# A change to a kernel

A Trainium2 kernel in raw Bass. Each change is traced through the code before it is run; then its result is given, and at the end why.

## The inputs

From the reference program:

~~~python
D_MODEL = 1024
BATCH = 1
SEQ = 1024
DEPTH = 2
GRID_W = 64
CTX_LEN = 256
N_MIXERS = 2
D_INNER = D_MODEL
HEAD_DIM = 64
N_HEADS = D_INNER // HEAD_DIM
N_FGROUPS = 8
FGROUP_DIM = D_INNER // N_FGROUPS
LORA_DECAY = 64
LORA_ICLR = 64
LORA_VRES = 32
N_DIR = 2
N_TSHIFT = 6
N_FOURIER = (DEPTH + 1) // 2
N_RWKV = DEPTH // 2
RMS_EPS = 1e-6
GN_EPS = 64e-5
kernel_name = "fnet_rwkv7_sandwich_adaln_prefix_trunk"
_drawn_inputs = setup_inputs
def setup_inputs(seed: int = 0) -> dict:
    key = jax.random.key(seed)
    ks = iter(jax.random.split(key, 40))
    nrm = lambda shape, s: jax.random.normal(next(ks), shape, jnp.float32) * s
    nv = max(N_RWKV - 1, 0)
    return {
        "x": nrm((BATCH, SEQ, D_MODEL), 1.0),
        "c": nrm((BATCH, D_MODEL), 1.0),
        "ctx": nrm((BATCH, CTX_LEN, D_MODEL), 1.0),
        "c_ctx": nrm((D_MODEL,), 1.0),
        "mod_w": nrm((DEPTH, D_MODEL, 3 * D_MODEL), D_MODEL ** -0.5),
        "mod_b": nrm((DEPTH, 3 * D_MODEL), 0.02),
        "norm_pre": 1.0 + nrm((DEPTH, D_MODEL), 0.05),
        "norm_post": 1.0 + nrm((DEPTH, D_MODEL), 0.05),
        "f_w_in": nrm((N_FOURIER, D_MODEL, 2 * D_INNER), D_MODEL ** -0.5),
        "f_w_mix": nrm((N_FOURIER, N_FGROUPS, FGROUP_DIM, FGROUP_DIM), FGROUP_DIM ** -0.5),
        "f_b_mix": nrm((N_FOURIER, D_INNER), 0.02),
        "f_w_out": nrm((N_FOURIER, D_INNER, D_MODEL), D_INNER ** -0.5),
        "r_mu": jax.random.uniform(next(ks), (N_RWKV, N_TSHIFT, D_MODEL), jnp.float32),
        "r_w_in": nrm((N_RWKV, 4, D_MODEL, D_INNER), D_MODEL ** -0.5),
        "r_w0": jax.random.uniform(next(ks), (N_RWKV, N_DIR, D_INNER), jnp.float32, minval=-3.0, maxval=0.5),
        "r_w1": nrm((N_RWKV, N_DIR, D_MODEL, LORA_DECAY), D_MODEL ** -0.5),
        "r_w2": nrm((N_RWKV, N_DIR, LORA_DECAY, D_INNER), 0.5 * LORA_DECAY ** -0.5),
        "r_a0": nrm((N_RWKV, N_DIR, D_INNER), 0.5),
        "r_a1": nrm((N_RWKV, N_DIR, D_MODEL, LORA_ICLR), D_MODEL ** -0.5),
        "r_a2": nrm((N_RWKV, N_DIR, LORA_ICLR, D_INNER), LORA_ICLR ** -0.5),
        "r_v0": nrm((nv, D_INNER), 0.5),
        "r_v1": nrm((nv, D_MODEL, LORA_VRES), D_MODEL ** -0.5),
        "r_v2": nrm((nv, LORA_VRES, D_INNER), LORA_VRES ** -0.5),
        "r_k_k": 1.0 + nrm((N_RWKV, D_INNER), 0.1),
        "r_k_a": 1.0 + nrm((N_RWKV, D_INNER), 0.1),
        "r_r_k": nrm((N_RWKV, N_HEADS, HEAD_DIM), 0.1),
        "r_ln_w": 1.0 + nrm((N_RWKV, D_INNER), 0.05),
        "r_ln_b": nrm((N_RWKV, D_INNER), 0.01),
        "r_w_out": nrm((N_RWKV, D_INNER, D_MODEL), D_INNER ** -0.5),
    }
def setup_inputs(seed=0):
    import zlib
    import numpy as np
    out = dict(_drawn_inputs(seed))
    spreads = {}
    factors = {'f_b_mix': 3.676, 'r_ln_w': 2.852, 'r_ln_b': 40.768}
    for name, (base, spread) in spreads.items():
        noise = np.random.default_rng([zlib.crc32(name.encode()), seed]).standard_normal(out[name].shape)
        drawn = base * np.exp(spread * noise) if base else spread * noise
        out[name] = __import__('jax').numpy.asarray(drawn.astype(out[name].dtype))
    for name, factor in factors.items():
        out[name] = (out[name] * factor).astype(out[name].dtype)
    return out
~~~

## The kernel

This version passes the check below. Parts that the changes do not touch are left out, as marked.

~~~python
from contextlib import ExitStack
import numpy as np
import concourse.bass as bass
from concourse import mybir
F32 = mybir.dt.float32
I32 = mybir.dt.int32
AX = mybir.AxisListType.X
ALU = mybir.AluOpType
ACT = mybir.ActivationFunctionType
P = 128
D = 1024
KT = D // P
# ... lines 13 to 17 left out
NDIR = 2
CH = 128
NCH = T // CH
# ... lines 21 to 37 left out
def build(nc, A):
    es = ExitStack()
    with es:
# ... lines 41 to 61 left out
        ps = es.enter_context(nc.psum_tensor("ps", [P, 8, 512], F32))
# ... lines 63 to 108 left out
        with ExitStack() as ph:
# ... lines 110 to 151 left out
            with nc.Block() as block:
# ... lines 153 to 327 left out
                def _(pe):
# ... lines 329 to 364 left out
                    def time_parts(bank, first, tab, mid=False):
                        n = tab.shape[2]
                        for q in range(2):
                            mm = pe.matmul(ps[:, bank, 0:n], ab[:, first + q, :], tab[:, q, :], start=q == 0, stop=q == 1 and not mid)
# ... lines 369 to 617 left out
        with ExitStack() as ph:
# ... lines 619 to 626 left out
            sa = [unit(3 + 2 * u, 2).rearrange("p (d t) -> p d t", d=NDIR) for u in range(2)]
            ksum = fo[:, 2, 1, 0:LAT]
            sw, vo = [fo[:, 0], fo[:, 1]], sa
# ... lines 630 to 672 left out
            with nc.Block() as block:
# ... lines 674 to 906 left out
                def _(act):
                    def up_sigmoid(e, b):
# ... lines 909 to 919 left out
                        for d in range(NDIR):
                            act.activation((sw, sa)[m][j % 2][:, d, a:a + n], ps[:, 6 + d, 0:n], ACT.Sigmoid,
# ... lines 922 to 936 left out
                    def factor(j):
# ... lines 938 to 940 left out
                        for d in range(NDIR):
                            act.activation(fo[:, 0, d], sa[j % 2][:, d], ACT.Identity, scale=vcol("k_a", j), bias=kam[:, j:j + 1]).then_inc(am_ready, 1)
# ... lines 943 to 1040 left out
                def _(v):
# ... lines 1042 to 1049 left out
                    def k_tile(j):
                        n = [0]
                        def count(ins):
                            n[0] += 1
                            ins.then_inc(kk_steps, 1)
# ... lines 1055 to 1070 left out
                        for d in range(NDIR):
                            count(v.scalar_tensor_tensor(fo[:, 1, d], fo[:, 2, 0], -1.0, sa[j % 2][:, d], ALU.mult, ALU.mult))
# ... lines 1073 to 1220 left out
        first = (load_tile, both_ways, head_sums, centre, squares, square_sums, deviation, inverse, by_deviation)
        scan(nc, es, sem, ps, A, fe_d, v_d, y_d, wl, first)
# ... lines 1223 to 1298 left out
                    def out_squares(n):
                        act.wait_ge(o_mm, n + 1)
                        if n >= 2:
                            act.wait_ge(res, n - 1)
                        sum_squares(act, t1[n % 2][:], oband(n), ss[:, n:n + 1]).then_inc(o_ss, 1)
                        act.wait_ge(o_ss, n + 1)
                        act.activation(rs[:, n:n + 1], ss[:, n:n + 1], ACT.Sqrt, scale=1.0 / D, bias=eps[:, 0:1]).then_inc(o_root, 1)
                    affine(0)
                    spread(1)
                    act.wait_ge(pb_mm, 1)
                    for b in range(2):
                        act.activation(pb[:, b * 512:b * 512 + 512], ps[:, 2 + b, :], ACT.Copy).then_inc(pb_out, 1)
                    for n in range(NL + 1):
                        if n:
                            out_squares(n - 1)
                        if n + 1 < NL:
                            affine(n + 1)
                        if n + 2 < NL:
                            spread(n + 2)
                @block.gpsimd
                def _(g):
                    post_diag(g, 1, 0, pd[:], pd_ready)
                    for n, t in enumerate(ORDER):
                        g.wait_ge(o_used, n + 1)
                        if n == 0:
                            g.wait_ge(x_in, 16)
                        g.tensor_tensor(x1[:, t], t1[n % 2][:], x1[:, t], ALU.add).then_inc(res, 1)
                @block.vector
                def _(v):
                    def means(n):
                        if n >= 2:
                            v.wait_ge(y_in[n % 2], n // 2 * 16)
                            v.wait_ge(turn_mm, (n - 1) * 2)
                        both_ways(v, n).then_inc(y_sum, 1)
                        v.wait_ge(y_sum, n)
                        head_sums(v, n).then_inc(summed, 1)
                        v.wait_ge(summed, n)
                        centre(v, n).then_inc(centred, 1)
                    def norm(n):
                        v.wait_ge(sq_ready, n)
                        square_sums(v, n).then_inc(sq_sum, 1)
                        v.wait_ge(root, n)
                        inverse(v, n).then_inc(inv, 1)
                        v.wait_ge(inv, n)
                        by_deviation(v, n).then_inc(normed, 1)
                    def gate(n):
                        r = n % 2
                        for i in two:
                            half = slice(i * 4, i * 4 + 4)
                            v.wait_ge(turned, n * KT + i * 4 + 4)
                            if n >= 2:
                                v.wait_ge(b_in[r], n // 2 * 16)
                            v.tensor_tensor(gl[r][:, half], gl[r][:, half], bi[r][:, half], ALU.add).then_inc(biased, 1)
                            v.wait_ge(biased, n * 2 + i + 1)
                            if n >= 2:
                                v.wait_ge(g_in[r], n // 2 * 16)
                            v.tensor_tensor(gl[r][:, half], gl[r][:, half], gi[r][:, half], ALU.mult).then_inc(gated, 1)
                    def out(n):
                        v.wait_ge(o_root, n + 1)
                        v.reciprocal(rs[:, n:n + 1], rs[:, n:n + 1]).then_inc(o_inv, 1)
                        v.wait_ge(o_inv, n + 1)
                        if n == 0:
                            v.wait_ge(pb_out, 2)
                        v.scalar_tensor_tensor(t1[n % 2][:], oband(n), rs[:, n:n + 1], pb[:], ALU.mult, ALU.mult).then_inc(o_used, 1)
                    means(1)
                    gate(0)
                    norm(1)
                    for n in range(NL + 1):
                        if n:
                            out(n - 1)
                        if n + 1 < NL:
                            gate(n + 1)
                        if n + 2 < NL:
                            means(n + 2)
                            norm(n + 2)
CK = 64
LEVELS = (2, 4, 8, 16, 32)
NMASK = 256 + 128 * len(LEVELS)
SETS = 5
PA = {"g0": 1, "g1": 2, "t2": 3, "m2": 4, "t4": 5}
# ... lines 1379 to 1385 stand in the diff
       "dve_first": [len(DA)] * NCH, "dve_second": [len(DB)] * NCH, "two": [2] * NCH, "four": [4] * NCH,
       "operands": [5, 5] + [6] * (NCH - 2), "rmask": LAT_ONLY(1), "y": LAT_ONLY(2),
       "state": [2] * (NCH - 1) + [1], "scaled": [4] * (NCH - 1) + [2]}
def count(per, j, cc, i):
    n = PER[per]
    full, rest = divmod(cc, NCH)
    return j * sum(n) + (full * sum(n) + sum(n[:rest]) + i)
def mirror(cc):
    c = cc % NCH
    return cc - c + (1 - c if c < 2 else NCH + 1 - c)
def scan(nc, es, sem, ps, A, fe_d, v_d, y_d, w_last, first):
    load_tile, both_ways, head_sums, centre, squares, square_sums, deviation, inverse, by_deviation = first
    ph = es.enter_context(ExitStack())
    def sb(name, shape, dt=F32):
        return ph.enter_context(nc.sbuf_tensor(name, shape, dt))
    two = range(2)
    B4 = 2 * NDIR
    own = lambda h: slice(h * HD, (h + 1) * HD)
    other = lambda h: own(1 - h)
    tab = sb("scan_tab", [P, 576])
    ident, strict, incl, restart = tab[:, 0:64], tab[:, 64:192], tab[:, 192:448], tab[:, 448:576]
    maskf = sb("mask_in", [P, NMASK])
    mask = sb("mask", [P, NMASK], I32)
    F = [sb(f"feat{s}", [P, 1792]) for s in two]
    cum = [sb(f"cum{s}", [P, B4, CK]) for s in two]
    E1 = [sb(f"decay{l}", [P, 272]) for l in range(SETS)]
    E3 = [sb(f"growth{s}", [P, B4, CK]) for s in two]
    bk = [sb(f"bk{s}", [P, B4, 2, CK]) for s in two]
    ar = [sb(f"ar{l}", [P, B4, 4, CK]) for l in range(SETS)]
    RBK, BKt, Q, Z = ([sb(f"{n}{l}", [P, 2, B4, CK]) for l in range(SETS)] for n in ("RBK", "BKt", "Q", "Z"))
    AT, MT1, MT = ([sb(f"{n}{s}", [P, B4, CK]) for s in two] for n in ("AT", "MT1_", "MT"))
    M_cols = [sb(f"M{s}", [P, B4 * CK + CK]) for s in two]
    TT_cols = {k: [sb(f"TT{k}_{s}", [P, B4 * CK + 2 * k]) for s in two] for k in LEVELS}
    blocks = lambda t: t[:, 0:B4 * CK].rearrange("p (b t) -> p b t", b=B4)
    M, TT = [blocks(t) for t in M_cols], {k: [blocks(t) for t in TT_cols[k]] for k in LEVELS}
    Rs = [sb(f"R{s}", [P, NDIR, CK]) for s in two]
    SP = sb("SP", [P, NDIR, CK])
    Y = [sb(f"Y{s}", [P, B4, CK]) for s in two]
    wl_in = sem("w_last_in")
    y0_in, y0_sum, y0_means, y0_centred, y0_sq, y0_sq_sum, y0_root, y0_inv = (sem(n) for n in (
        "tile0_in", "tile0_sum", "tile0_means", "tile0_centred", "tile0_sq", "tile0_sq_sum", "tile0_root", "tile0_inv"))
    y1_in, y0_normed = sem("tile1_in"), sem("tile0_normed")
    tab_in, msk = sem("scan_tab_in"), sem("mask_ready")
    ld_f, ld_v, y_st = [sem(f"feat_in{s}") for s in two], [sem(f"v_in{l}") for l in range(SETS)], [sem(f"y_stored{s}") for s in two]
    cum_ready, exp_ready, op_ready, sp_ready = sem("cum_ready"), sem("exp_ready"), sem("operands_ready"), sem("sp_ready")
    pa, pb, pr, psa, pst, py = (sem(n) for n in ("pe_first", "pe_second", "pe_r", "pe_sa", "pe_state", "pe_y"))
    aa, ab, ard, asa, ay = (sem(n) for n in ("act_first", "act_second", "act_r", "act_sa", "act_y"))
    da, db, drm, dst = (sem(n) for n in ("dve_first", "dve_second", "dve_rmask", "dve_state"))
    NMSK = 5 + 2 * 6
    is_lat = lambda cc: cc % NCH >= 2
    par = lambda cc: cc % 2
    lng = lambda cc: cc % SETS
    flat = lambda t: t.rearrange("p b t -> p (b t)")
    d4 = lambda a: a.rearrange("p (d b) t -> p d b t", d=2)
    def ge(eng, s, v):
        if v > 0:
            eng.wait_ge(s, v)
    def chunk_done(eng, j, cc):
        if is_lat(cc):
            ge(eng, py, count("y", j, cc, 2))
        else:
            ge(eng, pst, count("state", j, cc, 2))
    def turn(sub, t):
        return t[:, 0:4:3] if sub == 0 else t[:, 1:3]
    def gp(h, d, b):
        return ps[:, 2 * h + d, b * 256:(b + 1) * 256].rearrange("p (c t) -> p c t", c=4)
    def gcol(rows, banks, c):
        return ps[rows, banks, :].rearrange("p e (b c t) -> p e b c t", b=2, c=4)[:, :, :, c, :]
    lev = lambda bank: ps[:, bank, 0:256].rearrange("p (b t) -> p b t", b=B4)
    def changed(t, k):
        by_dir = t[:, 0:B4 * CK + 2 * k].rearrange("p (d x) -> p d x", d=2)[:, :, 0:2 * CK]
        return by_dir.rearrange("p d (i y) -> p d i y", y=2 * k)[:, :, :, 0:k]
    def runs(t, k):
        return t.rearrange("p (d i x) -> p d i x", d=2, x=k)
    def x_cols(t):
        return t.rearrange("p b (h x) -> p (b h) x", h=2)[:, 1:7].rearrange("p (d h) x -> p d h x", d=2)[:, :, 0:3:2]
    seq = lambda bank: ps[:, bank, 0:128].rearrange("p (d t) -> p d t", d=2)
    def decays(cc, rows, lo, ds):
        return E1[lng(cc)][rows, lo:lo + 2 * ds].rearrange("p (d x) -> p d x", d=2)
    def before(cc, rows):
# ... lines 1466 to 1473 left out
    with nc.Block() as block:
        @block.sync
        def _(sp):
            sp.dma_start(tab[:], A["stab"]).then_inc(tab_in, 16)
            sp.dma_start(maskf[:], A["smask"]).then_inc(tab_in, 16)
            def load_f(j, cc):
                s = par(cc)
# ... lines 1481 to 1494 left out
            def store_y(j, c):
                s = par(c)
# ... lines 1497 to 1499 left out
                        a = j * P + h * HD
                        sp.dma_start(y_d[cc - 2, :, d, a:a + HD].rearrange("(b t) v -> t b v", b=2), Y[s][own(h), 2 * d:2 * d + 2, :]).then_inc(y_st[s], 16)
            def period(j, c, ahead):
                if c + 4 >= 0 and (ahead or c + 4 < NCH):
                    load_f(j, c + 4)
                if c + 3 >= 0 and (ahead or c + 3 < NCH):
                    load_v(j, c + 3)
                if c >= 0 and is_lat(c):
                    store_y(j, c)
            for j in range(KT):
                for c in range(0 if j else -4, NCH):
                    period(j, c, j < KT - 1)
                    if j == KT - 1 and c == NCH - 3:
                        sp.wait_ge(y_st[0], KT * 256 - 64)
                        sp.wait_ge(y_st[1], KT * 256 - 128)
                        load_tile(sp, 0, y0_in, y0_in, y0_in)
                        load_tile(sp, 1, y1_in, y1_in, y1_in)
                if j == 0:
                    sp.dma_start(w_last[:], A["rwout"]).then_inc(wl_in, 16)
            sp.wait_ge(wl_in, 16)
            sp.wait_ge(y1_in, 48)
            for s in two:
                sp.wait_ge(y_st[s], KT * 4 * 64)
        @block.gpsimd
        def _(g):
            g.wait_ge(tab_in, 32)
            for l in range(SETS):
                g.memset(E1[l][:], 1.0).then_inc(msk, 1)
            for s in two:
                for e in [MT1[s]] + [TT[k][s] for k in LEVELS]:
                    g.tensor_copy(e[:], ident.unsqueeze(1).broadcast_to([P, B4, CK])).then_inc(msk, 1)
            def state_scaled(j, c, sub):
                l = lng(c)
                g.wait_ge(dst, count("four", j, c, 2 * sub) + 2)
                for h in two:
                    if h == 1 and sub == 0:
                        g.wait_ge(op_ready, count("operands", j, c + 3, 0) if j < KT - 1 else min(count("operands", j, c + 3, 0), count("operands", KT, 0, 0)))
                    g.tensor_tensor(SP[own(h)], turn(sub, Q[l][own(h), h]),
                                    pend_turn(c, own(h), sub).unsqueeze(2).broadcast_to([HD, NDIR, CK]),
                                    ALU.mult).then_inc(sp_ready, 1)
            def operands(j, cc):
                s, l = par(cc), lng(cc)
                every = slice(0, P)
                fe = lambda rows, lo, x: F[s][rows, lo:lo + 2 * x].rearrange("p (d x) -> p d x", d=2)[:, :, 0:P].rearrange("p d (b t) -> p d b t", b=2)
                g.wait_ge(exp_ready, count("two", j, cc, 2))
                if j or cc >= 3:
                    g.wait_ge(sp_ready, count("scaled", j, cc - 3, 4 if cc % NCH != 2 else 2))
                ge(g, pa, count("first", j, cc - 2, PA["g1"]))
                for slot, lo in ((0, 128), (1, 0)):
                    g.tensor_tensor(d4(bk[s][:, :, slot, :]), fe(every, lo, 768), d4(E3[s][:]), ALU.mult).then_inc(op_ready, 1)
                chunk_done(g, j, cc - SETS)
                for d in range(NDIR):
                    g.tensor_tensor(ar[l][:, 2 * d:2 * d + 2, 0::3, :], fe(every, 384, 256)[:, d].unsqueeze(2).broadcast_to([P, 2, 2, CK]),
                                    before(cc, every)[:, d].unsqueeze(2).broadcast_to([P, 2, 2, CK]), ALU.mult).then_inc(op_ready, 1)
                g.tensor_tensor(d4(ar[l][:, :, 2, :]), d4(ident.unsqueeze(1).broadcast_to([P, B4, CK])),
                                pend(cc, every).unsqueeze(3).broadcast_to([P, 2, 2, CK]), ALU.mult).then_inc(op_ready, 1)
                if is_lat(cc):
                    g.tensor_tensor(d4(ar[l][:, :, 1, :]), fe(every, 512, 640), upto(cc, every), ALU.mult).then_inc(op_ready, 1)
            def period(j, c, ahead):
                if c >= 0:
                    state_scaled(j, c, 0)
                    if c < NCH - 1:
                        state_scaled(j, c, 1)
                if ahead or c + 3 < NCH:
                    operands(j, c + 3)
            for j in range(KT):
                for c in range(0 if j else -3, NCH):
                    period(j, c, j < KT - 1)
        @block.scalar
        def _(act):
            act.wait_ge(msk, NMSK)
            def exps(j, cc):
                s, l = par(cc), lng(cc)
                act.wait_ge(cum_ready, count("two", j, cc, 2))
                chunk_done(act, j, cc - SETS)
                act.activation(E1[l][:, 0:264].rearrange("p (b y) -> p b y", y=66)[:, :, 1:CK + 1], cum[s][:], ACT.Exp, scale=-DECAY).then_inc(exp_ready, 1)
                ge(act, op_ready, count("operands", j, cc - 2, 2))
                act.activation(E3[s][:], cum[s][:], ACT.Exp, scale=DECAY).then_inc(exp_ready, 1)
            def first_at(j, cc):
                act.wait_ge(pa, count("first", j, cc, PA["g1"]))
# ... lines 1580 to 1586 stand in the diff
                act.activation(changed(M_cols[par(cc)], 2), changed(ps[:, 4, :], 2), ACT.Copy).then_inc(aa, 1)
            def second(j, cc, name):
                act.wait_ge(pb, count("second", j, cc, PB["mt32" if name == "xt" else name]))
                if name == "xt":
                    act.activation(x_cols(MT[par(cc)]), x_cols(lev(5)), ACT.Copy).then_inc(ab, 1)
                else:
                    k = int(name[1:])
                    act.activation(changed(M_cols[par(cc)], k), changed(ps[:, 5, :], k), ACT.Copy).then_inc(ab, 1)
            def r(j, c, sub):
                act.wait_ge(pr, count("two", j, c, sub + 1))
                act.activation(Rs[sub][:], seq(6), ACT.Copy).then_inc(ard, 1)
            def sa(j, c, sub):
                act.wait_ge(psa, count("two", j, c, sub + 1))
                for h in two:
                    act.activation(turn(sub, Z[lng(c)][own(h), h]), seq(7)[own(h)], ACT.Copy).then_inc(asa, 1)
            def y(j, c, sub):
                if sub == 0:
                    ge(act, y_st[par(c)], j * 256 + (c - 2) // 2 * 64)
                act.wait_ge(py, count("y", j, c, sub + 1))
                act.activation(turn(sub, Y[par(c)]), seq(7), ACT.Copy).then_inc(ay, 1)
            def period(j, c, ahead):
                A_, B_, Q_ = c + 2 >= 0 and (ahead or c + 2 < NCH), c + 1 >= 0 and (ahead or c + 1 < NCH), c >= 0
                if B_:
                    second(j, c + 1, "m4")
                if Q_:
                    r(j, c, 0)
                if ahead or c + 3 < NCH:
                    exps(j, c + 3)
                if Q_:
                    sa(j, c, 0)
                if A_:
                    first_at(j, c + 2)
                if B_:
                    second(j, c + 1, "m8")
                if A_:
                    first_bk(j, c + 2)
                if Q_ and is_lat(c):
                    y(j, c, 0)
                if Q_:
                    r(j, c, 1)
                    sa(j, c, 1)
                if B_:
                    second(j, c + 1, "m16")
                if Q_ and is_lat(c):
                    y(j, c, 1)
                if A_:
                    first_m2(j, c + 2)
                if B_:
                    second(j, c + 1, "xt")
            for j in range(KT):
                for c in range(0 if j else -3, NCH):
                    period(j, c, j < KT - 1)
            act.wait_ge(y0_centred, 1)
            squares(act, 0).then_inc(y0_sq, 1)
            act.wait_ge(y0_sq_sum, 1)
            deviation(act, 0).then_inc(y0_root, 1)
        @block.vector
        def _(v):
            v.wait_ge(tab_in, 32)
            v.wait_ge(msk, NMSK)
            v.tensor_copy(mask[:], maskf[:]).then_inc(msk, 1)
            for h in two:
                v.memset(turn(0, Q[0][own(h), h]), 0.0).then_inc(dst, 1)
            v.wait_ge(msk, NMSK + 1)
            def masked(k, cc, bank):
                lo = 256 + LEVELS.index(k) * 128
                return v.copy_predicated(changed(TT_cols[k][par(cc)], k), runs(mask[:, lo:lo + 128], k), changed(ps[:, bank, :], k))
            def cums(j, cc):
                s = par(cc)
                v.wait_ge(ld_f[s], j * 288 + (cc // NCH * 288 + 32 + cc % NCH // 2 * 64))
# ... lines 1657 to 1666 stand in the diff
                l = lng(cc)
                v.wait_ge(pa, count("first", j, cc, PA["g1"]))
                for h in two:
                    o = other(h)
                    v.tensor_tensor(d4(ar[l][o, :, 3 * h, :]), gcol(o, slice(2 * h, 2 * h + 2), 3 * h),
                                    strict[o].rearrange("p (d t) -> p d t", d=2).unsqueeze(2).broadcast_to([HD, 2, 2, CK]), ALU.mult).then_inc(da, 1)
            def first_r(j, cc):
                v.wait_ge(aa, count("act_first", j, cc, AA["bk"]))
                v.tensor_tensor(RBK[lng(cc)][:].rearrange("p h (d b) t -> p (h d) b t", b=2), gcol(slice(0, P), slice(0, 4), 1),
                                incl.rearrange("p (e t) -> p e t", e=4).unsqueeze(2).broadcast_to([P, 4, 2, CK]), ALU.mult).then_inc(drm, 1)
            def first_t(j, cc, k):
                v.wait_ge(pa, count("first", j, cc, PA[f"t{k}"]))
                masked(k, cc, 4).then_inc(da, 1)
            def first_mt2(j, cc):
                v.wait_ge(aa, count("act_first", j, cc, AA["m2"]))
                v.transpose(flat(MT[par(cc)][:]), flat(M[par(cc)])).then_inc(da, 1)
            def second_t(j, cc, k):
                v.wait_ge(pb, count("second", j, cc, PB[f"t{k}"]))
                masked(k, cc, 5).then_inc(db, 1)
            def second_mt(j, cc, k):
                v.wait_ge(ab, count("act_second", j, cc, AB[f"m{k}"]))
                v.transpose(flat(MT[par(cc)][:]), flat(M[par(cc)])).then_inc(db, 1)
            def state(j, c, sub):
                l = lng(c + sub)
                if c == NCH - 1 and sub == 1:
                    for h in two:
                        v.memset(turn(0, Q[l][own(h), h]), 0.0).then_inc(dst, 1)
                    return
                v.wait_ge(sp_ready, count("scaled", j, c, 2 * sub + 2))
                v.wait_ge(pst, count("state", j, c, sub + 1))
                for h in two:
                    v.tensor_tensor(turn(1 - sub, Q[l][own(h), h]), seq(6)[own(h)], SP[own(h)], ALU.add).then_inc(dst, 1)
            def period(j, c, ahead):
                A_, B_, Q_ = c + 2 >= 0 and (ahead or c + 2 < NCH), c + 1 >= 0 and (ahead or c + 1 < NCH), c >= 0
                if ahead or c + 3 < NCH:
                    cums(j, c + 3)
                if B_:
# ... lines 1704 to 1719 stand in the diff
                if Q_:
                    state(j, c, 1)
                if A_:
                    if is_lat(c + 2):
                        first_r(j, c + 2)
                    first_mt2(j, c + 2)
                if B_:
                    second_t(j, c + 1, 32)
                if A_:
                    first_t(j, c + 2, 4)
            for j in range(KT):
                for c in range(0 if j else -3, NCH):
                    period(j, c, j < KT - 1)
            v.wait_ge(y0_in, 48)
            both_ways(v, 0).then_inc(y0_sum, 1)
            v.wait_ge(y0_sum, 1)
            head_sums(v, 0).then_inc(y0_means, 1)
            v.wait_ge(y0_means, 1)
            centre(v, 0).then_inc(y0_centred, 1)
            v.wait_ge(y0_sq, 1)
            square_sums(v, 0).then_inc(y0_sq_sum, 1)
            v.wait_ge(y0_root, 1)
            inverse(v, 0).then_inc(y0_inv, 1)
            v.wait_ge(y0_inv, 1)
            by_deviation(v, 0).then_inc(y0_normed, 1)
            v.wait_ge(y0_normed, 1)
        @block.tensor
        def _(pe):
            pairs = [(d, h) for d in range(NDIR) for h in two]
            def products(j, cc, d):
                s, l = par(cc), lng(cc)
                if d == 0:
                    pe.wait_ge(op_ready, count("operands", j, cc + 1, 0))
                    ge(pe, aa, count("act_first", j, cc - 1, AA["bk"]))
                    ge(pe, da, count("dve_first", j, cc - 1, DA["ak1"]))
                    ge(pe, drm, count("rmask", j, cc, 0))
                cols = [slice(h, h + 3) if is_lat(cc) else slice(2 * h, 3 + h, 2 - h) for h in two]
                for b in two:
                    for h in two:
                        o = own(h)
                        mm = pe.matmul(gp(h, d, b)[:, cols[h], :], bk[s][o, 2 * d + b, :, :], ar[l][o, 2 * d + b, cols[h], :], start=True, stop=True)
                mm.then_inc(pa, 1)
            def level(out, L, R, done):
                for b in range(B4):
                    for h in two:
                        o = own(h)
                        mm = pe.matmul(out[o, b, :], L[o, b, :], R[o, b, :], start=True, stop=True)
                mm.then_inc(done, 1)
            def t2(j, cc):
                s = par(cc)
                pe.wait_ge(da, count("dve_first", j, cc, DA["m1"]))
                ge(pe, da, count("dve_first", j, cc - 1, DA["t4"]))
                level(lev(4), AT[s], M[s], pa)
            def m2(j, cc):
                s = par(cc)
                pe.wait_ge(da, count("dve_first", j, cc, DA["t2"]))
                level(lev(4), MT1[s], TT[2][s], pa)
            def t4(j, cc):
                s = par(cc)
                pe.wait_ge(aa, count("act_first", j, cc, AA["m2"]))
                level(lev(4), AT[s], M[s], pa)
            def m4(j, cc):
                s = par(cc)
                pe.wait_ge(da, count("dve_first", j, cc, DA["t4"]))
                ge(pe, ab, count("act_second", j, cc - 1, AB["xt"]))
                level(lev(5), MT[s], TT[4][s], pb)
            def t(j, cc, k):
                s = par(cc)
                pe.wait_ge(ab, count("act_second", j, cc, AB[f"m{k // 2}"]))
                level(lev(5), AT[s], M[s], pb)
            def m(j, cc, k):
                s = par(cc)
                pe.wait_ge(db, count("dve_second", j, cc, DB[f"t{k}"]))
                level(lev(5), MT[s], TT[k][s], pb)
            def mt32(j, cc):
                s = par(cc)
                pe.wait_ge(db, count("dve_second", j, cc, DB["t32"]))
                level(lev(5), TT[32][s], MT[s], pb)
            def at(sub, d):
                return 2 * d + (sub if d == 0 else 1 - sub)
            def r(j, c, sub):
                l = lng(c)
                pe.wait_ge(dst, count("four", j, c, 2 * sub) + 2)
                if sub == 0:
                    pe.wait_ge(ld_v[l], j * 256 + 128 + c // SETS * 128)
                    pe.wait_ge(da, count("dve_first", j, c, DA["ak1"]))
                for d, h in pairs:
                    mm = pe.matmul(seq(6)[own(h), d, :], ar[l][:, at(sub, d), 3 * h, :], Q[l][:, h, at(sub, d), :], start=True, stop=True)
                mm.then_inc(pr, 1)
            def sa(j, c, sub):
                pe.wait_ge(ard, count("two", j, c, sub + 1))
                if sub == 0:
                    pe.wait_ge(ab, count("act_second", j, c, AB["xt"]))
                ge(pe, ay, count("y", j, c, sub if is_lat(c) else 0))
                for d, h in pairs:
                    o = own(h)
                    mm = pe.matmul(seq(7)[o, d, :], MT[par(c)][o, at(sub, d), :], Rs[sub][o, d, :], start=True, stop=True)
                mm.then_inc(psa, 1)
            def state(j, c, sub):
                l = lng(c)
                if not is_lat(c):
                    pe.wait_ge(asa, count("four", j, c, 2 * sub + 2))
                if c == NCH - 1 and sub == 1:
                    return
                for d, h in pairs:
                    mm = pe.matmul(seq(6)[own(h), d, :], BKt[l][:, h, at(sub, d), :], Z[l][:, h, at(sub, d), :], start=True, stop=True)
                mm.then_inc(pst, 1)
            def y_state(j, c, sub):
                l = lng(c)
                pe.wait_ge(asa, count("four", j, c, 2 * sub + 2))
                if sub == 0:
                    pe.wait_ge(drm, count("rmask", j, c, 1))
                for d, h in pairs:
                    o = own(h)
                    pe.matmul(seq(7)[o, d, :], ar[l][o, at(sub, d), 1, :], Q[l][o, h, at(sub, d), :], start=d == 0, stop=False, skip_group_check=True)
            def y(j, c, sub):
                l = lng(c)
                for d, h in pairs:
                    mm = pe.matmul(seq(7)[own(h), d, :], RBK[l][:, h, at(sub, d), :], Z[l][:, h, at(sub, d), :], start=False, stop=True, skip_group_check=True)
                mm.then_inc(py, 1)
            def period(j, c, ahead):
                A_, B_, Q_ = c + 2 >= 0 and (ahead or c + 2 < NCH), c + 1 >= 0 and (ahead or c + 1 < NCH), c >= 0
                a, b = c + 2, c + 1
                lat = Q_ and is_lat(c)
                if Q_:
                    r(j, c, 0)
                if B_:
                    m4(j, b)
                if A_:
                    products(j, a, 0)
                if B_:
                    t(j, b, 8)
                if Q_:
                    sa(j, c, 0)
                if A_:
                    products(j, a, 1)
                if B_:
                    m(j, b, 8)
                if lat:
                    y_state(j, c, 0)
                if Q_:
# ... lines 1861 to 1874 stand in the diff
                    y_state(j, c, 1)
                if Q_:
                    state(j, c, 1)
                if lat:
                    y(j, c, 1)
                if A_:
                    m2(j, a)
                if B_:
                    t(j, b, 32)
                if A_:
                    t4(j, a)
                if B_:
                    mt32(j, b)
            pe.wait_ge(tab_in, 32)
            for j in range(KT):
                for c in range(0 if j else -2, NCH):
                    period(j, c, j < KT - 1)
    ph.close()
def kernel(x, c, ctx, c_ctx, mod_w, mod_b, norm_pre, norm_post, f_w_in, f_w_mix, f_b_mix, f_w_out,
           r_mu, r_w_in, r_w0, r_w1, r_w2, r_a0, r_a1, r_a2, r_v0, r_v1, r_v2,
           r_k_k, r_k_a, r_r_k, r_ln_w, r_ln_b, r_w_out):
    import concourse.bacc as bacc
    from concourse.bass_utils import run_bass_kernel_spmd
    n = lambda a: np.asarray(a)
    cols = lambda a: n(a).reshape(-1, P).T
    slabs = lambda w, e: np.ascontiguousarray(n(w).reshape(KT, P, e, P).transpose(2, 1, 0, 3))
    rows_of = lambda w: np.ascontiguousarray(w.reshape(KT, P, D).transpose(1, 0, 2))
    vec = np.ascontiguousarray(np.concatenate([cols(a) for a in (
        c, c_ctx, n(mod_b)[0], n(mod_b)[1], norm_pre, norm_post, f_b_mix, r_mu, r_w0, r_a0, r_k_k, r_k_a, r_r_k, r_ln_w, r_ln_b)], axis=1))
    ang = lambda a, b, m: 2 * np.pi * ((np.outer(np.arange(a), np.arange(b)) % m) / m)
    cg = ang(P, P, P)
    ctab = np.stack([np.cos(cg), np.sin(cg)], axis=1) / np.sqrt(P)
    QUART = HALF // 2
    tg = ang(QUART, HALF + 1, LAT)
    ct, st = np.cos(tg) / np.sqrt(LAT), np.sin(tg) / np.sqrt(LAT)
    st[0] = np.sin(np.pi * np.arange(HALF + 1) / 2) / np.sqrt(LAT)
    both = lambda a, b: np.stack([a, b], axis=1).reshape(2, P, 2, -1).transpose(1, 0, 2, 3)
    teven, todd = both(ct[:, 0::2], np.sin(tg[:, 0::2]) / np.sqrt(LAT)), both(ct[:, 1::2], st[:, 1::2])
    xg = ang(P, CTX, CTX)
    tctx = np.stack([np.cos(xg), -np.sin(xg)], axis=1) / np.sqrt(CTX)
    alt = (-1.0) ** np.arange(QUART + 1)
    tmid = np.concatenate([alt / np.sqrt(LAT), alt[:CTX] / np.sqrt(CTX)])[None]
    f = lambda a: np.ascontiguousarray(a.astype(np.float32))
    s, t = np.arange(P)[:, None] % CK, np.arange(CK)[None, :]
    low = [(t // (2 * k) == s // (2 * k)) & (s // k % 2 == 1) & (t // k % 2 == 0) for k in LEVELS]
    up1 = (t == s + 1) & (s % 2 == 0)
    dirs = lambda m, w: np.stack([m, w], axis=1)
    tab_levels = [dirs(up1, (t == s - 1) & (s % 2 == 1))] + [
        dirs(m, (t // (2 * k) == s // (2 * k)) & (s // k % 2 == 0) & (t // k % 2 == 1)) for k, m in zip(LEVELS, low)]
    first_cols = lambda k, d: [c for c in range(CK) if c // k % 2 == d]
    level_cols = lambda m, k: np.concatenate([m[:, d, first_cols(k, d)] for d in (0, 0, 1, 1)], axis=1)
    smask = np.concatenate([np.repeat(tab_levels[0], 2, axis=1).reshape(P, 256)] + [level_cols(m, k) for m, k in zip(tab_levels[1:], LEVELS)], axis=1)
    strict, incl = dirs(s < t, s > t), dirs(s <= t, s >= t)
    restart = np.tile(np.arange(P) % CK != 0, (P, 1))
    stab = np.concatenate([s == t, strict.reshape(P, 128), np.tile(incl.reshape(P, 128), (1, 2)), restart], axis=1)
    up = lambda w: n(w).reshape(NDIR * LORA, KT, P).transpose(1, 0, 2)
    down = lambda w: np.ascontiguousarray(n(w).reshape(NDIR, KT, P, LORA).transpose(2, 1, 0, 3).reshape(P, KT, P))
    arrays = {
        "vec": vec,
        "xt": np.ascontiguousarray(np.concatenate([n(ctx)[0], n(x)[0]], axis=0).T.reshape(KT, P, T)),
        "modw": np.ascontiguousarray(n(mod_w).reshape(2, KT, P, 3 * D)),
        "fwin": slabs(n(f_w_in)[0], 2 * KT), "fwout": rows_of(n(f_w_out)[0]), "rwout": rows_of(n(r_w_out)[0]),
        "xtok": np.ascontiguousarray(np.concatenate([n(ctx)[0], n(x)[0]], axis=0).reshape(T // P, P, D).transpose(1, 0, 2)),
        "rwin": np.concatenate([slabs(n(r_w_in)[0, i], KT) for i in (1, 2, 0, 3)], axis=0),
        "wmix": np.ascontiguousarray(n(f_w_mix)[0].transpose(1, 0, 2)),
        "stab": f(stab), "smask": f(smask),
        "ctab": f(ctab), "teven": f(teven), "todd": f(todd), "tmid": f(tmid), "tctx": f(tctx),
        "w1": down(n(r_w1)[0]), "a1": down(n(r_a1)[0]),
        "w2a2": np.ascontiguousarray(np.stack([up(n(r_w2)[0]), up(n(r_a2)[0])], axis=2)),
    }
    nc = bacc.Bacc("TRN2", target_bir_lowering=False, num_devices=1)
    A = {k: nc.dram_tensor(f"in_{k}", a.shape, F32, kind="ExternalInput").ap() for k, a in arrays.items()}
    A["out"] = nc.dram_tensor("out", [LAT // P, P, D], F32, kind="ExternalOutput").ap()
    build(nc, A)
    r = run_bass_kernel_spmd(nc, [{f"in_{k}": a for k, a in arrays.items()}], core_ids=[0])
    return r.results[0]["out"].reshape(1, LAT, D)
~~~

## The check

Each version is built for the chip and then run in the instruction-level simulator with its race detector on. The run must end, and the outputs must be finite and agree with the reference within bounds. A version can fail by a data race, a semaphore race, a deadlock, NaN or inf, wrong values, a read of memory that it has not written, or a refusal by the build. The simulator fills memory that was never written with NaN and refuses most reads of bytes that still belong to an earlier tile.

## Change 1, to the kernel above

~~~diff
--- before.py
+++ after.py
@@ -1379,7 +1379,7 @@
 PB = {"m4": 1, "t8": 2, "m8": 3, "t16": 4, "m16": 5, "t32": 6, "mt32": 7}
 AA = {"at0": 1, "at1": 2, "bk": 3, "m2": 4}
 AB = {"m4": 1, "m8": 2, "m16": 3, "xt": 4}
-DA = {"ak0": 1, "ak1": 2, "mt1": 3, "m1": 4, "t2": 5, "mt2": 6, "t4": 7}
+DA = {"mt1": 1, "m1": 2, "ak0": 3, "ak1": 4, "t2": 5, "mt2": 6, "t4": 7}
 DB = {"mt4": 1, "t8": 2, "mt8": 3, "t16": 4, "mt16": 5, "t32": 6}
 LAT_ONLY = lambda n: [0, 0] + [n] * (NCH - 2)
 PER = {"first": [len(PA)] * NCH, "second": [len(PB)] * NCH, "act_first": [len(AA)] * NCH, "act_second": [len(AB)] * NCH,
@@ -1580,7 +1580,7 @@
                 for h in two:
                     act.activation(d4(AT[par(cc)][own(h)]), gcol(own(h), slice(2 * h, 2 * h + 2), 3 * h), ACT.Copy).then_inc(aa, 1)
             def first_bk(j, cc):
-                act.wait_ge(da, count("dve_first", j, cc, DA["ak1"]))
+                act.wait_ge(pa, count("first", j, cc, PA["g1"]))
                 act.activation(BKt[lng(cc)][:].rearrange("p h (d b) t -> p (h d) b t", b=2), gcol(slice(0, P), slice(0, 4), 2), ACT.Copy).then_inc(aa, 1)
             def first_m2(j, cc):
                 act.wait_ge(pa, count("first", j, cc, PA["m2"]))
@@ -1657,10 +1657,12 @@
                 ge(v, exp_ready, count("two", j, cc - 2, 2))
                 v.tensor_tensor_scan(flat(cum[s][:, 0:2]), restart, F[s][:, 256:384], 0.0, ALU.mult, ALU.add).then_inc(cum_ready, 1)
                 v.tensor_tensor_scan(flat(cum[s][:, 2:4])[:, ::-1], restart, F[s][:, 1024:1152][:, ::-1], 0.0, ALU.mult, ALU.add).then_inc(cum_ready, 1)
-            def first_x(j, cc):
+            def first_mt1(j, cc):
                 s = par(cc)
                 v.wait_ge(aa, count("act_first", j, cc, AA["at1"]))
                 v.copy_predicated(flat(MT1[s][:]), mask[:, 0:256], flat(AT[s][:])).then_inc(da, 1)
+            def first_m1(j, cc):
+                s = par(cc)
                 v.wait_ge(da, count("dve_first", j, cc, DA["mt1"]))
                 v.transpose(flat(M[s]), flat(MT1[s][:])).then_inc(da, 1)
             def first_ak(j, cc):
@@ -1704,16 +1706,16 @@
                     second_mt(j, c + 1, 4)
                     second_t(j, c + 1, 8)
                 if A_:
-                    first_ak(j, c + 2)
+                    first_mt1(j, c + 2)
                 if Q_:
                     state(j, c, 0)
+                if A_:
+                    first_m1(j, c + 2)
                 if B_:
                     second_mt(j, c + 1, 8)
-                if A_:
-                    first_x(j, c + 2)
-                if B_:
                     second_t(j, c + 1, 16)
                 if A_:
+                    first_ak(j, c + 2)
                     first_t(j, c + 2, 2)
                 if B_:
                     second_mt(j, c + 1, 16)
@@ -1861,14 +1863,14 @@
                     state(j, c, 0)
                 if lat:
                     y(j, c, 0)
-                if Q_:
-                    r(j, c, 1)
                 if B_:
                     t(j, b, 16)
                 if Q_:
-                    sa(j, c, 1)
+                    r(j, c, 1)
                 if A_:
                     t2(j, a)
+                if Q_:
+                    sa(j, c, 1)
                 if B_:
                     m(j, b, 16)
                 if lat:
~~~

### Trace

1. The hunks, in order.
- `DA` is renumbered: mt1=1, m1=2, ak0=3, ak1=4, with t2, mt2 and t4 kept. Semaphore `da`.
- `first_bk` (ScalarE) waits on `pa` g1 instead of `da` ak1. It reads banks 0-3 and writes `BKt`.
- `first_x` splits into `first_mt1` (writes `MT1`) and `first_m1` (writes `M`).
- VectorE's period puts mt1 before `state(c,0)`, m1 after it, and `first_ak` after `second_t(…,16)`.
- TensorE's period becomes t16, `r(c,1)`, t2, `sa(c,1)`, over banks 5, 6, 4, 7.

2. Do the numbers match the new order? For one chunk VectorE increments `da` at mt1 (1), m1 (2), ak h=0 (3), ak h=1 (4), t2 (5), mt2 (6), t4 (7). That is the dictionary, and the total of 7 is unchanged. At j=0, cc=0, m1 waits for 1, t2 on TensorE for 2, and `r` for 4. At j=0, cc=1 the same waits are 8, 9 and 11. Only VectorE increments `da`, so no other increment can meet a wait.

3. Does t2 lose something when `DA["m1"]` no longer implies ak? It reads `AT[s]` and `M[s]` and writes bank 4. `M[s]` is finished at m1; m1 follows mt1, which waited on `aa` at1. The bank's previous reader is covered by `ge(pe, da, … cc - 1, DA["t4"])`. Nothing in t2 touches `ar` or banks 0-3.

4. Can the new order deadlock? Middle trip c=4, a=6, b=5.
- TensorE: products(6) → m8(5) → y_state, state, y of (4,0) → t16(5) → r(4,1) → t2(6) → sa(4,1) → m16(5).
- VectorE mt1(6) needs at1, which follows ScalarE `sa(4,0)` and products. `state(4,0)` needs `pst`, incremented before t16. m1(6) then releases t2.
- t16 needs only ScalarE m8. `second_t(5,16)` then releases m16, and ak needs only g1.
- ScalarE `r(4,1)` follows bk and `y(4,0)`, whose producers precede t16. m16 on ScalarE follows `sa(4,1)`, as on TensorE.

First trip c=-2 has only A work: products(0), at, mt1, m1, t2, ak, t2 mask. Last trip c=NCH-1 with `ahead` false has only Q work. No cycle in any of the three.

5. Are moved writes safe against older readers? `MT1[s]` and `M[s]` of chunk a reuse chunk c's storage. Chunk c's t32 on TensorE precedes products(a), whose `pa` reaches at1 and then mt1; the VectorE transposes of that `M` are earlier too, and mt1 to m1 carries a `da` wait. ak writes `ar` rows `other(h)`, slot 3h; products read slots h..h+2 on `own(h)`, so those halves are disjoint. `r` and the next products still wait for ak1. `BKt[l]` has five slots, and `chunk_done(act, j, cc - SETS)` in `exps`, earlier on ScalarE, covers its old readers.

6. What did the removed `da` wait order? `first_bk` reads `gcol(slice(0, P), slice(0, 4), 2)`: all four quadrants of banks 0-3. `first_ak` reads `gcol(o, slice(2 * h, 2 * h + 2), 3 * h)`: partitions 64-127 of banks 0-1, then 0-63 of banks 2-3. The columns differ but bank and quadrant coincide. The Trainium skill's PSUM page states that a ScalarE read against a VectorE read of one bank and quadrant raises a collision, even at disjoint columns.

7. Does anything else order them? After the edit both wait only on g1. At c=-2 VectorE runs mt1, m1, ak once at1 arrives, while ScalarE goes straight from at1 to bk. No VectorE wait before ak names `aa` bk; the first is `first_r`, after ak. In the middle trip ak follows t16, and t16 needs `ab` m8, which ScalarE issues before bk. The chain therefore starts ahead of bk and says nothing about its completion. By contrast `first_at` and `first_ak` overlap harmlessly: at uses `own(h)` rows and ak the opposite rows.

8. Is an actual overlap certain? At c=-2 bk covers 512 elements per partition, while VectorE does two 256-element operations with a semaphore between them first. The times are near each other and bk may finish first; in middle trips t16 adds more delay. A detector going by ordering would report it, one going by simulated time might not.

9. Weighing: numbering, buffer reuse and progress all close. What stays open is the unordered ScalarE/VectorE pair on banks 0-3, first met at c=-2. Values would not change in a simulator that tolerates concurrent reads, so a pass remains quite possible. The forecast is a PSUM bank conflict between `first_bk` and `first_ak`.

Verdict before the run: it fails with a data race (chance of passing: 42 in 100).

### Result

The version failed with a data race.

~~~text
PsumBankConflict: PSUM bank conflict (core 0): DVE READ(ps) and the earlier Activation READ(ps) both use PSUM bank 0, partitions 64-95, and nothing orders them: the earlier instruction is Activation instruction #509 and engine DVE is only synchronized with Activation instructions through #508.
Prior Instruction I-7901 : ACT Activation wait:S[pe_first]>=2 out=[dt.float32@BKt0_set:[[512, 128], [1, 512]]] in=[dt.float32@ps_set+128:[[4096, 128], [256, 8], [1, 64]], 0, 1, 0] func=ActivationFunctionType.Copy  update:S[act_first]++1
Current Instruction I-10625 : DVE TensorTensor wait:S[pe_first]>=2 out=[dt.float32@ar0_set+65536:[[1024, 64], [256, 4], [1, 64]]] in=[dt.float32@ps_set+262144:[[4096, 64], [256, 4], [1, 64]], dt.float32@scan_tab_set+36928:[[576, 64], [64, 2], [0, 2], [1, 64]]] op=AluOpType.mult  update:S[dve_first]++1
~~~

## Trying a fix

Steps 6 and 7 found this fault. `PsumBankConflict` names ScalarE's #509, the `first_bk` copy into `BKt0`, and the `DVE` read of `ps` in `first_ak`, both waiting for `pe_first` 2. The repair must order the pair; waiting in `first_ak` keeps `first_bk` early.

~~~diff
--- before.py
+++ after.py
@@ -1668,5 +1668,5 @@
             def first_ak(j, cc):
                 l = lng(cc)
-                v.wait_ge(pa, count("first", j, cc, PA["g1"]))
+                v.wait_ge(aa, count("act_first", j, cc, AA["bk"]))
                 for h in two:
                     o = other(h)
~~~

The wait for `AA["bk"]`, which is 3 for chunk 0, completes `first_bk` before either half of `first_ak`, and `first_bk` itself waited for g1. The new risk is a cycle: `first_bk` follows only ScalarE's m8, whose mask step t8 precedes `first_ak` on VectorE, and the second products, so none appears. A left-over slip in the reordered TensorE work on banks 4 to 7 could still show, but the waits traced there hold. Chance of passing: 89 in 100.

The patched version passed the check.

The run confirms that the wait orders the pair; the patched version was not run on a chip. The patch cures the fault and keeps every hunk of the change, giving up only the overlap of `first_ak` with the same chunk's `first_bk`. A `da` wait in `first_bk` would also order them, at the price of that hunk. The forecast's "follows only ScalarE's m8" and the second products is false: `first_bk` also follows `first_at` of its own chunk, and `r(c, 0)`, `exps` and `sa(c, 0)` on ScalarE where they run.

## Why change 1 failed

The deciding rule is that no two engines may use one PSUM bank and quadrant unordered. It comes from the message and from the Trainium skill's page on PSUM, which measured read against read. Before the change, `first_bk`'s wait on `DA["ak1"]` protected these lines.

A chip is exposed too: by that page, overlapping reads raise the collision error and mostly return wrong data. Whether these two would overlap in time is not run.

The trace in hindsight. The forecast was right. Step 6 decided it by matching bank and quadrant although the columns differ; step 7 found the missing order and the right trip.

Step 7's "the first is `first_r`, after ak" holds for the waits that name bk. At c=-2, however, the chunk is 0 and `is_lat` is false, so `first_r` does not run there, and the next `aa` wait after ak is `first_mt2`'s on m2.

Step 4 is false in "c=-2 has only A work": `ahead` is true, so VectorE also runs `cums(0, 1)` and ScalarE `exps(0, 1)`. That trip is also the first for TensorE alone; the ScalarE, VectorE and GpSimd loops start at c=-3.

Step 7 is false in "`first_at` and `first_ak` overlap harmlessly": after the change `first_ak` follows `first_mt1`, whose wait on at1 puts both `first_at` copies of that chunk before it. The rows that step names are disjoint all the same.

The result settles step 8's doubt: the message reports missing synchronization ("nothing orders them"). The patched version's pass bears out step 4's finding that the new order has no cycle, here with `first_ak` waiting for bk in place of g1.

To carry over. When a change replaces a wait on another engine's last PSUM read by a wait on the matmul, compare bank and 32-partition quadrant of the two readers, not columns: ScalarE and VectorE reads of the same ones need an order.
